# A change to a kernel

A Trainium2 kernel in raw Bass. Each change is traced through the code before it is run; then its result is given, and at the end why.

## The inputs

From the reference program:

~~~python
D_MODEL = 2048
BATCH = 1
SEQ = 256
DEPTH = 2
N_MIXERS = 4
N_REPEAT = max(DEPTH // N_MIXERS, 1)
BLK = 128
NEG = -1e30
EPS = 1e-6
F32 = jnp.float32
REL_BUCKETS = 32
REL_MAX_DIST = 2048
REL_HEADS = 32
MLA_HEADS = 16
MLA_Q_RANK = 512
MLA_KV_RANK = 512
MLA_NOPE = 128
MLA_ROPE = 64
MLA_V = 128
ROPE_THETA = 10000.0
SWA_Q_HEADS = 32
SWA_KV_HEADS = 4
SWA_HEAD_DIM = 64
SWA_WINDOW = 128
DIL_HEADS = 32
DIL_HEAD_DIM = 64
DIL_PAIRS = ((128, 1), (512, 4), (2048, 16))
FOX_HEADS = 16
FOX_HEAD_DIM = 128
D_FF = 5632
CONV_WIDTH = 3
kernel_name = 'hybrid_interleaved_mla_swa_dilated_fox'
_drawn_inputs = setup_inputs
def setup_inputs(seed: int = 0) -> dict:
    key = jax.random.key(seed)
    ks = iter(jax.random.split(key, 32))
    R, D = N_REPEAT, D_MODEL
    def w(shape, fan_in):
        return jax.random.normal(next(ks), shape, F32) * fan_in ** -0.5
    def gain(shape):
        return 1.0 + 0.02 * jax.random.normal(next(ks), shape, F32)
    def small(shape, scale):
        return scale * jax.random.normal(next(ks), shape, F32)
    x = jax.random.normal(next(ks), (BATCH, SEQ, D), F32)
    offset = jax.random.randint(next(ks), (BATCH, 1), 0, 1024, dtype=jnp.int32)
    positions = offset + jnp.arange(SEQ, dtype=jnp.int32)[None, :]
    swa_qkv = (SWA_Q_HEADS + 2 * SWA_KV_HEADS) * SWA_HEAD_DIM
    return {
        'x': x,
        'positions': positions,
        'rel_bias': small((REL_BUCKETS, REL_HEADS), 0.3),
        'norm_mix': gain((DEPTH, D)),
        'norm_ffn': gain((DEPTH, D)),
        'mla_w_in': w((R, D, MLA_Q_RANK + MLA_KV_RANK + MLA_ROPE), D),
        'mla_g_q': gain((R, MLA_Q_RANK)),
        'mla_g_kv': gain((R, MLA_KV_RANK)),
        'mla_w_qb': w((R, MLA_Q_RANK, MLA_HEADS * (MLA_NOPE + MLA_ROPE)), MLA_Q_RANK),
        'mla_w_kvb': w((R, MLA_KV_RANK, MLA_HEADS * (MLA_NOPE + MLA_V)), MLA_KV_RANK),
        'mla_w_o': w((R, MLA_HEADS * MLA_V, D), MLA_HEADS * MLA_V),
        'swa_w_qkv': w((R, D, swa_qkv), D),
        'swa_b_qkv': small((R, swa_qkv), 0.02),
        'swa_sinks': small((R, SWA_Q_HEADS), 0.5),
        'swa_w_o': w((R, SWA_Q_HEADS * SWA_HEAD_DIM, D), SWA_Q_HEADS * SWA_HEAD_DIM),
        'swa_b_o': small((R, D), 0.02),
        'dil_w_qkv': w((R, D, 3 * DIL_HEADS * DIL_HEAD_DIM), D),
        'dil_w_o': w((R, DIL_HEADS * DIL_HEAD_DIM, D), DIL_HEADS * DIL_HEAD_DIM),
        'fox_w_in': w((R, D, 3 * FOX_HEADS * FOX_HEAD_DIM + FOX_HEADS), D),
        'fox_b_f': 2.0 + small((R, FOX_HEADS), 0.5),
        'fox_w_o': w((R, FOX_HEADS * FOX_HEAD_DIM, D), FOX_HEADS * FOX_HEAD_DIM),
        'ffn_w_in': w((DEPTH, D, 2 * D_FF), D),
        'ffn_conv_w': w((DEPTH, CONV_WIDTH, 2 * D_FF), CONV_WIDTH),
        'ffn_conv_b': small((DEPTH, 2 * D_FF), 0.01),
        'ffn_w_out': w((DEPTH, D_FF, D), D_FF),
        'final_norm': gain((D,)),
    }
def setup_inputs(seed=0):
    import zlib
    import numpy as np
    out = dict(_drawn_inputs(seed))
    spreads = {}
    factors = {'norm_mix': 5.507,
     'norm_ffn': 2.704,
     'mla_g_q': 8.0,
     'mla_g_kv': 8.0,
     'swa_b_qkv': 3.205,
     'swa_sinks': 31.234,
     'swa_b_o': 24.264,
     'ffn_conv_b': 5.372,
     'final_norm': 7.424}
    for name, (base, spread) in spreads.items():
        noise = np.random.default_rng([zlib.crc32(name.encode()), seed]).standard_normal(out[name].shape)
        drawn = base * np.exp(spread * noise) if base else spread * noise
        out[name] = __import__('jax').numpy.asarray(drawn.astype(out[name].dtype))
    for name, factor in factors.items():
        out[name] = (out[name] * factor).astype(out[name].dtype)
    return out
~~~

## The kernel

This version passes the check below. Parts that the changes do not touch are left out, as marked.

~~~python
import math
from contextlib import ExitStack
import numpy as np
import concourse.bass as bass
from concourse import mybir
F32 = mybir.dt.float32
F32R = mybir.dt.float32r
I32 = mybir.dt.int32
ALU = mybir.AluOpType
ACT = mybir.ActivationFunctionType
P = 128
T = 256
D = 2048
KT = D // P
FF = 5632
FT = FF // P
RANK = 512
HEADS_A, NOPE, ROPE, VDIM = 16, 128, 64, 128
HEADS_B, KV_B, DH = 32, 4, 64
# ... lines 20 to 23 left out
BUCKETS, MAX_DIST, WINDOW = 32, 2048, 128
SLOTS = 4
CH = 1024
# ... lines 27 to 29 left out
QCOLS = 2 * (NOPE + ROPE)
# ... lines 31 to 37 left out
PC_END = PC_CONVB + 2 * CT
class Phase:
    def __init__(self, chunk0, chunks, group0, groups):
        self.c0, self.n, self.g0, self.ng = chunk0, chunks, group0, groups
# ... lines 42 to 50 left out
PH, CHUNKS = phases()
# ... lines 52 to 55 left out
UNITS_A, UNITS_B = HEADS_A // 2, HEADS_B // 2
Q_AHEAD = [2 * QCOLS if 2 * k + AHEAD_2 + 1 < 2 * UNITS_A else CH for k in range(UNITS_A)]
def b_count(g):
    first = g.c if g.i is None else g.c + g.k
# ... lines 60 to 69 left out
class Lin:
    def __init__(self, c, k=0, i=None):
        self.c, self.k, self.i = c, k, i
    def __add__(self, d):
        return Lin(self.c + d, self.k, self.i)
    def __sub__(self, d):
        return self + (-d)
    def times(self, m):
        return Lin(self.c * m, self.k * m, self.i)
    def over(self, d):
        assert self.i is None or self.k % d == 0
        return Lin(self.c // d, self.k // d, self.i)
    def mod(self, d):
        assert self.i is None or self.k % d == 0
        return self.c % d
    @property
    def v(self):
        return self.c if self.i is None else self.i * self.k + self.c
def sl(n, size):
    return slice(n.v, n.v + size) if n.i is None else bass.ds(n.v, size)
def repeat(eng, start, end, body):
    if end > start:
        with eng.Fori(start, end) as i:
            body(i)
class Steps:
    def __init__(self, eng, sem):
        self.eng, self.sem, self.n, self.at = eng, sem, 0, None
# ... lines 97 to 102 left out
    def loop(self, start, end, per, body):
# ... lines 104 to 106 left out
            body(i)
            assert self.n == n0 - start * per + per, f"steps in the loop: {self.n - n0 + start * per}"
# ... lines 109 to 115 stand in the diff
    top = [(nc.sbuf_base + 63) // 64 * 64]
    def region(nbytes):
# ... lines 118 to 121 left out
    def place(name, shape, dt, at):
        return nc.alloc_sbuf_tensor_at(name, shape, dt, offset=at)
# ... lines 124 to 135 left out
    ident = new("ident", [P, P])
# ... lines 137 to 149 left out
    ra = region(KT * 2 * T * 4)
    op_in = place("op_in", [P, KT, 2, T], F32R, ra)
    yt = place("yt", [P, 2, D], F32, ra)
    gain_row = place("gain_row", [P, D], F32, ra + 2 * D * 4)
    h_blocks = [place(f"h_blocks{b}", [P, 4 * T], F32, ra + 3 * D * 4 + 4 * T * 4 * b) for b in range(2)]
    probs_t = [place("probs_t0", [P, 2, 384], F32, ra), place("probs_t1", [P, 2, 384], F32, ra + 29312)]
    scores_sb = place("scores_sb", [P, 2, 2, 384], F32, ra + 3072)
# ... lines 157 to 164 stand in the diff
    r_o = rg + 57344
    op_ffn = [place("op_ffn0", [P, FT, 2, T], F32R, rg), place("op_ffn1", [P, FT, 2, T], F32R, rg + 160)]
# ... lines 167 to 169 left out
    op_att = place("op_att", [P, KT, 2, T], F32R, r_o)
    op_lat = place("op_lat", [P, 8, 2, T], F32R, r_o)
    onehot = place("onehot", [BUCKETS + 1, 384], F32, rg + 20480)
    relb = place("relb", [BUCKETS + 1, HEADS_B], F32, rg + 22016)
    q_nope = place("q_nope", [P, HEADS_A, T], F32, rg)
    q_rope = place("q_rope", [P, UNITS_A, T], F32, rg + 16384)
    k_nope = place("k_nope", [P, HEADS_A, T], F32, rg + 24576)
    v_mla = place("v_mla", [P, 2, HEADS_A * VDIM], F32, rg + 40960)
    q_halves = place("q_halves", [P, UNITS_A, 2, T], F32R, r_o + 16384)
    x_tok = place("x_tok", [P, 2, D], F32, rg)
    diag = place("diag", [P, T], F32, r_o + 25600)
# ... lines 181 to 187 stand in the diff
    ang = place("ang", [P, T], F32, r_o + 22016)
    turn = place("turn", [P, T], F32, r_o + 23040)
    posi = place("posi", [P, T], I32, r_o + 24064)
    invf = place("invf", [P, 1], F32, r_o + 25088)
# ... lines 192 to 200 left out
    with ctx:
        ps = ctx.enter_context(nc.psum_tensor("ps", [P, 8, 512], F32))
        def sem(name):
            return ctx.enter_context(nc.semaphore(name))
# ... lines 205 to 216 left out
        rope_in = sem("rope_in")
# ... lines 218 to 225 left out
        brow_ready = sem("brow_ready")
# ... lines 227 to 231 left out
        banks_free = sem("banks_free")
# ... lines 233 to 238 left out
        dve_done = sem("dve_done")
        pool_done = sem("pool_done")
# ... lines 241 to 248 stand in the diff
        v_win_ready = sem("v_win_ready")
        k_ready = sem("k_ready")
        k_both_ready = sem("k_both_ready")
        q_win_ready = sem("q_win_ready")
# ... lines 253 to 259 stand in the diff
        exps_done = sem("exps_done")
        probs_ready = sem("probs_ready")
# ... lines 262 to 280 left out
        def _(sp):
            def x_tiles(q):
                sp.dma_start(h[:, 2 * q:2 * q + 2, :], xt[:, 2 * q * T:2 * (q + 1) * T]).then_inc(x_in[q], 16)
            def load(n, cols=CH):
                s = n.mod(SLOTS)
                if n.i is not None or n.c >= SLOTS:
                    sp.wait_ge(lo_ready, (n - (SLOTS - 1)).v)
                sp.dma_start(raw[s][:, 0:cols], weights[sl(n.times(P), P), 0:cols]).then_inc(raw_full[s], 16)
            for q in range(SLOTS):
                x_tiles(q)
                rows = slice(q * P, (q + 1) * P)
                sp.dma_start(raw[q][:, 0:COLS], weights[rows, 0:COLS]).then_inc(first_raw[q], 16)
                sp.dma_start(raw[q][:, COLS:CH], weights[rows, COLS:CH]).then_inc(raw_full[q], 16)
            x_tiles(4)
            x_tiles(5)
            sp.dma_start(ident[:, :], c_ident).then_inc(c_in, 16)
            load(Lin(SLOTS))
            x_tiles(6)
            x_tiles(7)
            load(Lin(SLOTS + 1))
# ... lines 301 to 307 stand in the diff
            sp.dma_start(relb[0:BUCKETS, :], rel_bias).then_inc(rope_in, 16)
            for k in range(4):
                half, cols = k // 2, slice(k % 2 * CH, (k % 2 + 1) * CH)
                sp.dma_start(x_tok[:, half, cols], x_rows[half * P:(half + 1) * P, cols]).then_inc(x_rows_in[half], 16)
# ... lines 312 to 318 left out
            for half in range(2):
                for ready, q in ((y_dve, 2), (y_act, 0), (y_dve, 3), (y_act, 1))[:4 - half]:
                    sp.wait_ge(ready, 2 * half + q % 2 + 1)
                    cols = slice(q * COLS, (q + 1) * COLS)
                    sp.dma_start(out[half * P:(half + 1) * P, cols], yt[:, half, cols]).then_inc(stored, 16)
            sp.wait_ge(stored, 128)
            sp.wait_ge(bias_out, 16)
        @block.tensor
        def _(pe):
            mm = nc.tensor.matmul
# ... lines 329 to 358 left out
            def banks_of(g):
                if g.i is not None or g.c >= 2:
                    pe.wait_ge(banks_free, (g - 1).v)
# ... lines 362 to 386 left out
            for g in range(2):
                for c in range(SLOTS if g == 0 else 0, 8):
# ... lines 389 to 391 left out
                    if g == 1 and c == 5:
                        pe.wait_ge(banks_free, 1)
                        pe.wait_ge(x_diag, 1)
                        mm(ps[:, 3, 0:T], ones[:, :], diag[:, :], start=True, stop=True).then_inc(norm_sum, 1)
# ... lines 396 to 405 left out
            pe.wait_ge(brow_ready, 1)
            pe.wait_ge(banks_free, 2)
# ... lines 408 to 420 stand in the diff
                for c in range(2):
                    n = k.times(2) + (ph.c0 + c)
                    s = n.mod(SLOTS)
                    pe.wait_ge(lo_ready, (n + 1).v)
                    for m in range(3):
                        for kt in range(2):
                            w = slice(kt * QCOLS + m * P, kt * QCOLS + (m + 1) * P)
                            x = op_lat[:, 2 * c + kt, :, :]
                            o = ps[:, b0 + m // 2, m % 2 * T:(m % 2 + 1) * T]
                            mm(o, w_hi[s][:, w], x[:, 0, :], start=c == 0 and kt == 0 and m != 1, stop=False)
                            mm(o, w_lo[s][:, w], x[:, 0, :], start=False, stop=False)
                            z = mm(o, w_hi[s][:, w], x[:, 1, :], start=False, stop=c == 1 and kt == 1 and m != 0)
# ... lines 433 to 470 stand in the diff
                        pe.wait_ge(maxima_done, u + u0 - 1)
                    scores(u, banks[0] + 2 * (u % 2)).then_inc(scores_done, 1)
# ... lines 473 to 490 left out
                pe.wait_ge(banks_free, inputs.g1 - 1)
# ... lines 492 to 494 left out
                pe.wait_ge(banks_free, inputs.g1)
# ... lines 496 to 505 left out
                early(2)
                value(units - 1)
# ... lines 508 to 521 stand in the diff
                    pe.wait_ge(v_ready, PH["a_kv"].ng)
                for hh in range(2):
                    v = slice((2 * u + hh) * VDIM, (2 * u + hh + 1) * VDIM)
                    mm(ps[:, bank, hh * T:(hh + 1) * T], v_mla[:, 0, v], probs_t[u % 2][:, hh, 0:T],
# ... lines 526 to 529 left out
            def early_chunk(ph, per_unit, u0):
                def chunk(c):
                    pe.wait_ge(outputs_lo, u0 + per_unit * (c + 1))
                    w_chunk(Lin(ph.c0 + c), op_att, 2 * c, c == 0, False, 4 * (ph.g0 % 2)).then_inc(chunk_used, 1)
                return chunk
            def groups(ph, op, kts, first_wait, norm=None, rs_cols=False, start=0, end=None):
                per = kts // 2
                turns = (ph.n // (2 * per)) if end is None else end
                def body(i, first=False):
                    for gi in range(2):
# ... lines 540 to 542 left out
                        b0 = banks_of(g)
                        for c in range(start if first and gi == 0 else 0, per):
                            if first and gi == 0:
                                first_wait(c)
                            w_chunk(Lin(ph.c0 + gi * per + c, 2 * per, i), op, 2 * c, c == 0, c == per - 1,
                                    b0).then_inc(chunk_used, 1)
                            if first and gi == 0 and c == 4 and norm is not None:
                                pe.wait_ge(banks_free, ph.g0)
# ... lines 551 to 563 left out
            b0 = banks_of(Lin(ph.g0))
            for c in range(8):
# ... lines 566 to 570 left out
                if c == 4:
                    pe.wait_ge(banks_free, ph.g0)
# ... lines 573 to 585 left out
            def q_chunk(n):
                g, c = PH["b_in"].g0 + (n - PH["b_in"].c0) // 8, (n - PH["b_in"].c0) % 8
                if c == 0:
                    pe.wait_ge(banks_free, {1: g - 1, 2: g - 1, 3: g - 2, 4: g - 2}[g - PH["b_in"].g0])
                narrow_chunk(n, op_in, 2 * c, c == 0, c == 7, b_banks(g))
            def out_chunk(i):
                m, c = OUT_EARLY[i]
                if c == 0:
                    pe.wait_ge(banks_free, PH["b_in"].g0 + 4 + m)
                pe.wait_ge(outputs_lo, UNITS_A + 2 * c + 2)
# ... lines 596 to 651 left out
            for gi in range(2, 4):
                b0 = banks_of(Lin(ph.g0 + gi))
# ... lines 654 to 671 left out
            for g in range(4):
                b0 = 4 * (g % 2)
# ... lines 674 to 688 left out
        def _(act):
            f = nc.scalar.activation
            def split(n, cols=CH):
# ... lines 692 to 697 left out
                f(w_hi[s][:, 0:cols], raw[s][:, 0:cols], ACT.Copy).then_inc(hi_ready, 1)
            def b_half(g, last_chunk, tiles=4):
                act.wait_ge(chunk_used, (last_chunk + 1).v)
                if g.i is not None or g.c >= 1:
                    act.wait_ge(banks_free, g.v)
                b0 = 4 * g.mod(2)
                f(half_b[:, 0:tiles, :], ps[:, b0:b0 + tiles, T:2 * T], ACT.Copy).then_inc(b_copied, 1)
            def op_high(k, dst):
                act.wait_ge(operand_in_cv, (k - (OP0["lat"] - 1)).v)
                f(dst, cv[:, :, :], ACT.Copy).then_inc(operand_hi, 1)
            def latent_root(norm, dst, bank, scale=1.0):
                act.wait_ge(norm_sum, norm + 1)
                f(dst, ps[:, bank, 0:T], ACT.Sqrt, scale=1.0 / RANK / scale ** 2).then_inc(norm_root_taken, 1)
# ... lines 711 to 717 left out
            act.dma_start(par[:, 0:P], params[:, 0:P]).then_inc(par_in, 16)
# ... lines 719 to 723 left out
            for q in range(SLOTS):
# ... lines 725 to 727 left out
                f(w_hi[q][:, 0:COLS], raw[q][:, 0:COLS], ACT.Copy).then_inc(first_hi, 1)
                x_high(2 * q + 1).then_inc(operand_hi, 1)
                act.wait_ge(raw_full[q], 16)
                f(w_hi[q][:, COLS:CH], raw[q][:, COLS:CH], ACT.Copy).then_inc(hi_ready, 1)
# ... lines 732 to 737 left out
            for c in range(AHEAD, ph.n + AHEAD_2):
# ... lines 739 to 746 left out
                if c == 16:
                    act.wait_ge(norm_sum, 1)
                    f(inv_rms[:, :], ps[:, 3, 0:T], ACT.Copy).then_inc(norm_root_taken, 1)
                    latent_root(1, rsq[:, :], 2, scale=(NOPE + ROPE) ** -0.5)
                if c == 19:
                    act.wait_ge(angle_ready, 1)
                    f(sin[:, :], sin[:, :], ACT.Sin)
                    f(cos[:, :], cos[:, :], ACT.Sin).then_inc(trig_ready, 1)
# ... lines 755 to 761 left out
                if c == 21:
                    act.wait_ge(bias_row_product, 1)
                    f(brow[:, :], ps[0:HEADS_B, 6, 0:384], ACT.Copy).then_inc(brow_ready, 1)
            ph = PH["a_q"]
            def q_group(k, cols):
                act.wait_ge(chunk_used, (k.times(2) + (ph.c0 + 2)).v)
# ... lines 768 to 778 stand in the diff
                        op_high(Lin(OP0["lat"] + 1), op_lat[:, 4:8, 0, :])
            for k in range(UNITS_A):
                q_group(Lin(k), Q_AHEAD[k])
# ... lines 782 to 811 stand in the diff
                    act.wait_ge(maxima_done, (u + u0 + 1).v)
                    for hh in range(2):
                        for q, cols in ((0, slice(0, P)), (1, slice(P, 384))):
# ... lines 815 to 818 left out
                def pt_copy(u):
# ... lines 820 to 822 left out
                    f(probs_t[u.mod(2)][:, :, :], ps[:, banks[1]:banks[1] + 2, 0:384],
                      ACT.Copy).then_inc(probs_t_copied, 1)
# ... lines 825 to 849 left out
            def residual(ph, kts, k0, second=False):
                per = kts // 2
                def body(i, t=0):
                    for j in range(2 * per):
                        split(Lin(ph.c0 + AHEAD + j + 2 * per * t, 2 * per, i))
                        gi, at = divmod(j, per)
# ... lines 856 to 861 left out
            def ffn_in(ph, layer, k0):
                def body(i):
                    for j in range(16):
                        split(Lin(ph.c0 + AHEAD + j, 16, i))
                        if j in (3, 11):
                            gi = j // 8
# ... lines 868 to 937 left out
            def scale_rows(half):
                act.wait_ge(y_rs_ready, half + 1)
                for q in range(2):
                    cols = slice(q * COLS, (q + 1) * COLS)
                    f(yt[:, half, cols], yt[:, half, cols], ACT.Copy, scale=y_rs[:, half:half + 1]).then_inc(y_act, 1)
# ... lines 943 to 962 left out
        def _(dve):
            v = nc.vector
            done = Steps(dve, dve_done)
            def split(n, cols=CH):
# ... lines 967 to 970 left out
                v.tensor_tensor(w_lo[s][:, 0:cols], raw[s][:, 0:cols], w_hi[s][:, 0:cols].bitcast(F32),
                                ALU.subtract).then_inc(lo_ready, 1)
            def spread(a, tiles):
                return bass.AP(a.tensor, a.offset, [list(a.ap[0]), [0, tiles], [1, T]])
# ... lines 975 to 982 left out
            def op_low(k, dst, hi):
                dve.wait_ge(operand_hi, (k + 1).v)
                v.tensor_tensor(dst, cv[:, :, :], hi.bitcast(F32), ALU.subtract).then_inc(operand_lo, 1)
# ... lines 986 to 993 left out
            for q in range(SLOTS):
# ... lines 995 to 998 left out
                half_low(q, slice(0, COLS)).then_inc(first_lo, 1)
# ... lines 1000 to 1002 left out
                half_low(q, slice(COLS, CH)).then_inc(lo_ready, 1)
# ... lines 1004 to 1020 left out
            def inverse(norm, dst):
                dve.wait_ge(norm_root_taken, norm + 1)
                for d in dst:
                    done(v.reciprocal(d, d))
# ... lines 1025 to 1031 stand in the diff
                done(v.tensor_scalar(ang[:, :], turn[:, :], invf[:, 0:1], None, ALU.mult))
                done.sync()
                done(v.tensor_scalar(turn[:, :], ang[:, :], 1.0 / (2 * math.pi), magic, ALU.mult, ALU.add))
# ... lines 1035 to 1044 left out
            def bounded_angles():
# ... lines 1046 to 1053 left out
                v.tensor_scalar(cos[:, :], cos[:, :], lim, -lim, ALU.min, ALU.max).then_inc(angle_ready, 1)
            def sum_banks(g, tiles, dst, src=None):
                dve.wait_ge(b_copied, b_count(g).v)
                b0 = 4 * g.mod(2)
                return v.tensor_tensor(dst, ps[:, b0:b0 + tiles, 0:T], half_b[:, 0:tiles, :], ALU.add)
            def scaled(g, tiles, dst, r):
                sum_banks(g, tiles, dst).then_inc(banks_free, 1)
                dve.wait_ge(banks_free, (g + 1).v)
                done(v.tensor_tensor(dst, dst, spread(r[:, :], tiles), ALU.mult))
                done.sync()
            def latent(g, r, gain):
                dve.wait_ge(operand_lo, OP0["lat"] + g)
                dve.wait_ge(banks_free, g + 1)
# ... lines 1067 to 1070 left out
            for c in range(AHEAD, ph.n + AHEAD_2):
                split(Lin(c), CH if c < ph.n else 2 * QCOLS)
                if c == 11:
                    sum_banks(Lin(0), 4, cg[:, :, :]).then_inc(banks_free, 1)
# ... lines 1075 to 1087 left out
                if c == 17:
                    dve.wait_ge(operand_in_cv, 1)
                    sum_banks(Lin(1), 4, cg[:, :, :]).then_inc(banks_free, 1)
                    operand(Lin(OP0["lat"]), op_lat, Lin(0))
                if c == 19:
                    sum_banks(Lin(2), 1, xk[:, :]).then_inc(banks_free, 1)
                    dve.wait_ge(banks_free, 3)
                    v.tensor_tensor(xk[:, :], xk[:, :], inv_rms[:, :], ALU.mult).then_inc(k_rope_ready, 1)
# ... lines 1096 to 1123 stand in the diff
                    latent(1, rsk, PC_GKV)
                if k == 5:
                    operand(Lin(OP0["lat"] + 1), op_lat, Lin(4))
            ph = PH["a_kv"]
            def kv_group(k, splits=True):
                g = k + ph.g0
                sum_banks(g, 2, k_nope[:, sl(k.times(2), 2), :]).then_inc(banks_free, 1)
# ... lines 1131 to 1154 stand in the diff
                    dve.wait_ge(scores_done, (u + u0 + 1).v)
                    if u.i is not None or u.c >= 2:
# ... lines 1157 to 1165 left out
                    v.tensor_scalar(neg_max[:, p, :], ri[:, p, :], -1.0, None, ALU.mult).then_inc(maxima_done, 1)
# ... lines 1167 to 1205 left out
            def add_residual(g, tile0, last_chunk, bias):
                dve.wait_ge(chunk_used, (last_chunk + 1).v)
                dve.wait_ge(banks_free, g.v)
                b0 = 4 * g.mod(2)
# ... lines 1210 to 1218 left out
                v.tensor_tensor(hh, hh, ps[:, b0:b0 + 4, T:2 * T], ALU.add).then_inc(banks_free, 1)
                dve.wait_ge(banks_free, (g + 1).v)
            def residual(ph, kts, k0, gain, bias=None, second=False):
                per = kts // 2
                turns = ph.n // (2 * per)
                def body(i, t=0):
                    for j in range(2 * per):
                        split(Lin(ph.c0 + AHEAD + j + 2 * per * t, 2 * per, i))
                        gi, at = divmod(j, per)
# ... lines 1228 to 1256 left out
            def ffn_in(ph, layer, k0):
                def body(i):
                    for j in range(16):
                        split(Lin(ph.c0 + AHEAD + j, 16, i))
                        gi = j // 8
# ... lines 1262 to 1295 left out
            b0 = 4 * (ph.g0 % 2)
# ... lines 1297 to 1416 left out
            def add_rows(g, half):
                o = ps[:, 4 * (g % 2) + half, :].rearrange("p (m t) -> p m t", m=4)
                v.tensor_tensor(rows(g, half), o, rows(g, half), ALU.add).then_inc(y_summed, 1)
            def gain_rows(g, half):
                cols = slice(g * COLS, (g + 1) * COLS)
                dve.wait_ge(y_summed, 2 * g + half + 1)
                v.tensor_tensor(yt[:, half, cols].rearrange("p (m t) -> p m t", m=4), rows(g, half),
                                gain_row[:, cols].rearrange("p (m t) -> p m t", m=4), ALU.mult).then_inc(y_gained, 1)
# ... lines 1425 to 1427 left out
            for g in range(4):
                for c in range(FT // 2):
# ... lines 1430 to 1443 left out
                    if g == 3 and c == 2:
# ... lines 1445 to 1449 left out
                        v.tensor_scalar(y_rest[:, :], y_rest[:, :], EPS, None, ALU.add).then_inc(y_rest_ready, 1)
            for half in range(2):
# ... lines 1452 to 1461 left out
                for q in range(2, 4):
                    cols = slice(q * COLS, (q + 1) * COLS)
                    v.tensor_scalar(yt[:, half, cols], yt[:, half, cols], y_rs[:, half:half + 1], None,
                                    ALU.mult).then_inc(y_dve, 1)
        @block.gpsimd
        def _(pool):
# ... lines 1468 to 1473 left out
            def squares(src, tmp, acc, more=None):
# ... lines 1475 to 1481 left out
                if more is not None:
                    pool.wait_ge(x_diag, 1)
# ... lines 1484 to 1490 stand in the diff
                pool.wait_ge(banks_free, g + 1)
                if g == 1:
                    pool.wait_ge(k_rope_ready, 1)
# ... lines 1494 to 1499 left out
            pool.dma_start(mask[:, :], c_mask).then_inc(mask_in, 16)
            pool.wait_ge(brow_ready, 2)
            pool.wait_ge(v_ready, PH["a_kv"].ng - 1)
            pool.dma_start(bias_dram, bass.AP(brow[:, :].tensor, brow[:, :].offset,
                                              [list(brow[:, :].ap[0]), [0, P], [1, 384]])).then_inc(bias_out, 16)
            def residual_squares(ph, sq0):
                def body(i):
                    for gi in range(2):
                        pool.wait_ge(banks_free, Lin(ph.g0 + gi + 1, 2, i).v)
                        squares(h[:, sl(Lin(4 * gi, 8, i), 4), :], cg[:, :, :], sqa)
                        pool.wait_ge(squares_added, Lin(sq0 + gi + 1, 2, i).v)
# ... lines 1511 to 1522 left out
            pool.dma_start(sinkc[:, :], bass.AP(swa_sinks.tensor, 0, [[0, P], [1, HEADS_B]])).then_inc(sinks_in, 16)
            pool.dma_start(bvrow, bass.AP(swa_b_v.tensor, 0, [[0, P], [1, T]])).then_inc(sinks_in, 16)
# ... lines 1525 to 1530 left out
            pool.dma_start(gain_row[:, :], bass.AP(final_gain.tensor, 0, [[0, P], [1, D]])).then_inc(gain_row_in, 16)
            for g in range(4):
# ... lines 1533 to 1536 left out
                pool.wait_ge(h_written[g], 4 * 16)
                for half in range(2):
                    rows = bass.AP(h_dram.tensor, (4 * g * T + half * P) * P, [[P, P], [T * P, 4], [1, P]])
# ... lines 1540 to 1553 stand in the diff
    mask = np.concatenate([tri, np.zeros((P, P), np.float32), tri], axis=1)
    dist = 255 - np.arange(384)
    n = np.clip(dist, 0, WINDOW - 1)
    exact = BUCKETS // 2
    big = exact + (np.log(np.maximum(n, 1) / exact) / math.log(MAX_DIST / exact) * (BUCKETS - exact)).astype(np.int32)
    bucket = np.where(n < exact, n, np.minimum(big, BUCKETS - 1))
    valid = (dist >= 0) & (dist <= WINDOW - 1)
# ... lines 1561 to 1567 stand in the diff
    nc = bacc.Bacc("TRN2", target_bir_lowering=False, num_devices=1)
    at = lambda name, *shape: np.asarray(inputs[name]).reshape(shape)
    rows = lambda *names: np.concatenate([at(n, -1, P) for n in names])
    params = np.zeros((PC_END, P), np.float32)
# ... lines 1572 to 1574 left out
    def fill(chunk, w, cols, width=COLS):
# ... lines 1576 to 1578 left out
        for j, col in enumerate(cols):
            block = w[:, col:col + width].reshape(n, per, P, width).transpose(0, 2, 1, 3).reshape(n, P, per * width)
            stream[chunk + j * n:chunk + (j + 1) * n, :, 0:per * width] = block
# ... lines 1582 to 1592 stand in the diff
    fill(PH["a_out"].c0, at("mla_w_o", HEADS_A * VDIM, D), blocks(0, 4))
    fill(PH["b_out"].c0, at("swa_w_o", HEADS_B * DH, D), blocks(0, 4))
    early = stream[PH["b_out"].c0:PH["b_out"].c0 + 16].copy()
# ... lines 1596 to 1622 left out
~~~

## The check

Each version is built for the chip and then run in the instruction-level simulator with its race detector on. The run must end, and the outputs must be finite and agree with the reference within bounds. A version can fail by a data race, a semaphore race, a deadlock, NaN or inf, wrong values, a read of memory that it has not written, or a refusal by the build. The simulator fills memory that was never written with NaN and refuses most reads of bytes that still belong to an earlier tile.

## Change 1, to the kernel above

~~~diff
--- before.py
+++ after.py
@@ -109,7 +109,7 @@
         if end > start:
             repeat(self.eng, start, end, inner)
         self.n, self.at = n0 + (end - start) * per, None
-def build(nc, xt, x_rows, final_gain, positions, rel_bias, params, weights, swa_b_v, swa_sinks, c_ident, c_rot, c_invf, c_mask,
+def build(nc, xt, x_rows, final_gain, positions, rel_bias, params, weights, swa_b_v, swa_sinks, c_ident, c_invf, c_mask,
           c_onehot, out):
     bias_dram = nc.dram_tensor("bias_rows", [HEADS_B, P, 384], F32, kind="Internal").ap()
     h_dram = nc.dram_tensor("h_rows", [KT, T, P], F32, kind="Internal").ap()
@@ -157,8 +157,8 @@
     k_halves = place("k_halves", [P, 2, T], F32R, ra + 9216)
     mask = place("mask", [P, 384], F32, ra + 19456)
     k_rope = place("k_rope", [P, T], F32, ra + 20992)
-    xr = place("xr", [P, 2, T], F32, ra + 22016)
-    xc = place("xc", [P, 2, T], F32, ra + 24064)
+    xc = place("xc", [P, 2, 2, T], F32, ra + 11264)
+    q_low = place("q_low", [P, 2, T], F32R, ra + 15360)
     xk = place("xk", [P, T], F32, ra + 26112)
     brow = place("brow", [HEADS_B, 384], F32, ra + 27136)
     rg = region(FT * 2 * T * 4 + 160)
@@ -181,7 +181,6 @@
     diag_eps = place("diag_eps", [P, T], F32, r_o + 26624)
     cos = place("cos", [P, T], F32, r_o + 16384)
     sin = place("sin", [P, T], F32, r_o + 17408)
-    rot = place("rot", [P, P], F32, r_o + 18432)
     rsq = place("rsq", [P, T], F32, r_o + 18944)
     rsk = place("rsk", [P, T], F32, r_o + 19968)
     sqb = place("sqb", [P, T], F32, r_o + 20992)
@@ -241,8 +240,7 @@
         angle_ready = sem("angle_ready")
         trig_ready = sem("trig_ready")
         k_rope_ready = sem("k_rope_ready")
-        rope_rotated = sem("rope_rotated")
-        rope_read = sem("rope_read")
+        k_turned = sem("k_turned")
         q_ready = sem("q_ready")
         q_rope_ready = sem("q_rope_ready")
         v_ready = sem("v_ready")
@@ -253,7 +251,10 @@
         nsink_ready = sem("nsink_ready")
         conv_ready = sem("conv_ready")
         silu_ready = sem("silu_ready")
+        k_hi = sem("k_hi")
+        k_lo = sem("k_lo")
         rope_hi = sem("rope_hi")
+        rope_low_made = sem("rope_low_made")
         rope_lo = sem("rope_lo")
         scores_done = sem("scores_done")
         maxima_done = sem("maxima_done")
@@ -301,7 +302,6 @@
             load(Lin(SLOTS + 2))
             load(Lin(SLOTS + 3))
             sp.dma_start(par[:, P:PC_END], params[:, P:PC_END]).then_inc(conv_in, 16)
-            sp.dma_start(rot[:, :], c_rot).then_inc(rope_in, 16)
             sp.dma_start(invf[:, :], c_invf).then_inc(rope_in, 16)
             sp.dma_start(posi[:, :], bass.AP(positions.tensor, 0, [[0, P], [1, T]])).then_inc(rope_in, 16)
             sp.dma_start(onehot[:, :], c_onehot).then_inc(rope_in, 16)
@@ -408,13 +408,6 @@
             pe.wait_ge(c_in, 16)
             mm(ps[0:HEADS_B, 6, 0:384], relb[:, :], onehot[:, :], start=True, stop=True).then_inc(bias_row_product, 1)
             ph = PH["a_q"]
-            def rotate(r, bank, src):
-                if r.i is not None or r.c >= 1:
-                    pe.wait_ge(banks_free, (r + PH["a_q"].g0).v)
-                    pe.wait_ge(rope_read, r.v)
-                else:
-                    pe.wait_ge(k_rope_ready, 1)
-                mm(ps[:, bank, 0:T], rot[:, :], src, start=True, stop=True).then_inc(rope_rotated, 1)
             def q_group(k):
                 b0 = 3 * (k + 1).mod(2)
                 pe.wait_ge(banks_free, (k + (ph.g0 - 1)).v)
@@ -433,38 +426,26 @@
                     z.then_inc(chunk_used, 1)
             pe.wait_ge(operand_lo, OP0["lat"] + 1)
             pe.wait_ge(norm_root_taken, 2)
-            q_group(Lin(0))
-            pe.wait_ge(rope_in, 5 * 16)
-            pe.wait_ge(brow_ready, 2)
-            rotate(Lin(0), 6, xk[:, :])
-            for k in range(1, UNITS_A - 1):
+            for k in range(UNITS_A):
                 q_group(Lin(k))
-                rotate(Lin(k), 6, xr[:, (k + 1) % 2, :])
                 if k == 2:
                     sum_squares(2, sqb, 7)
-            q_group(Lin(7))
-            rotate(Lin(7), 3, xr[:, 0, :])
             ph = PH["a_kv"]
             pe.wait_ge(operand_lo, OP0["lat"] + 2)
-            pe.wait_ge(rope_read, 7)
+            pe.wait_ge(brow_ready, 2)
             pe.wait_ge(norm_root_taken, 3)
             def value_columns(w, k):
                 return w[:, k * COLS:(k + 1) * COLS].rearrange("p (h c) -> p h c", h=2)[:, :, P:2 * P]
-            def kv_turn(i, first=False):
+            def kv_turn(i):
                 for gi in range(2):
                     g = Lin(ph.g0 + gi, 2, i)
-                    if first and gi == 1:
-                        pe.wait_ge(rope_read, 9)
                     b0 = banks_of(g)
                     for c in range(2):
                         n = Lin(ph.c0 + 2 * gi + c, 4, i)
                         w_chunk(n, op_lat, 4 + 2 * c, c == 0, c == 1, b0, tiles=(0, 2))
                         token_chunk(n, op_lat, 4 + 2 * c, c == 0, c == 1, b0 + 2,
                                     value_columns).then_inc(chunk_used, 1)
-                        if first and gi == 0 and c == 0:
-                            rotate(Lin(8), 3, xr[:, 1, :])
-            kv_turn(None, True)
-            repeat(pe, 1, 4, kv_turn)
+            repeat(pe, 0, 4, kv_turn)
             def attention(u0, units, scores, values, banks, inputs, early):
                 def score(u):
                     if u >= 2:
@@ -508,14 +489,18 @@
             def scores_a(u, bank):
                 if u == 0:
                     pe.wait_ge(q_ready, UNITS_A)
-                pe.wait_ge(rope_lo, u + 2)
+                    pe.wait_ge(k_lo, 1)
+                pe.wait_ge(rope_lo, u // 2 + 1)
+                blocks = ((0, P, 0), (P, T, P))
                 for hh in range(2):
-                    for q0, keys, o in ((0, P, 0), (P, T, P)):
-                        o = ps[:, bank + hh, o:o + keys]
-                        mm(o, q_nope[:, 2 * u + hh, q0:q0 + P], k_nope[:, 2 * u + hh, 0:keys], start=True, stop=False)
-                        q = q_halves[:, u, hh, q0:q0 + P]
-                        mm(o, q, k_halves[:, 0, 0:keys], start=False, stop=False)
-                        z = mm(o, q, k_halves[:, 1, 0:keys], start=False, stop=True)
+                    for q0, keys, o in blocks:
+                        mm(ps[:, bank + hh, o:o + keys], q_nope[:, 2 * u + hh, q0:q0 + P], k_nope[:, 2 * u + hh, 0:keys],
+                           start=q0 == 0, stop=False)
+                for hh in range(2):
+                    for q0, keys, o in blocks:
+                        for k in range(2):
+                            z = mm(ps[:, bank + hh, o:o + keys], q_halves[:, u, hh, q0:q0 + P], k_halves[:, k, 0:keys],
+                                   start=False, stop=q0 == P and k == 1)
                 return z
             def values_a(u, bank):
                 if u == 0:
@@ -768,11 +753,8 @@
                 b0 = 3 * (k + 1).mod(2)
                 f(q_nope[:, sl(k.times(2), 2), :], ps[:, b0, :].rearrange("p (m t) -> p m t", m=2),
                   ACT.Copy).then_inc(q_ready, 1)
-                if k.i is not None or k.c >= 2:
-                    act.wait_ge(q_rope_ready, k.v)
-                else:
-                    act.wait_ge(banks_free, (k + ph.g0).v)
-                f(xr[:, k.mod(2), :], ps[:, b0 + 1, 0:T], ACT.Copy).then_inc(banks_free, 1)
+                act.wait_ge(banks_free, (k + ph.g0).v)
+                f(q_rope[:, sl(k, 1), :], ps[:, b0 + 1, 0:T], ACT.Copy).then_inc(banks_free, 1)
                 for c in range(2):
                     split(k.times(2) + (ph.c0 + AHEAD_2 + c), cols)
                     if c == 0 and k.c == 5:
@@ -782,30 +764,35 @@
                 if k == 2:
                     latent_root(2, rsk[:, :], 7)
             ph = PH["a_kv"]
-            def kv_group(k, splits=True):
+            def kv_group(k, shift=None):
                 g = k + ph.g0
                 b0 = 4 * g.mod(2)
                 act.wait_ge(chunk_used, (k.times(2) + (ph.c0 + 2)).v)
                 f(v_mla[:, :, sl(k.times(T), T)], ps[:, b0 + 2:b0 + 4, 0:T], ACT.Copy).then_inc(v_ready, 1)
                 b_half(g, k.times(2) + (ph.c0 + 1), tiles=2)
-                if splits:
-                    for c in range(2):
+                for c in range(2):
+                    if k.c < 7:
                         split(k.times(2) + (ph.c0 + AHEAD_2 + c))
-            def rope_high(u):
-                for hh in range(2):
-                    r = slice(64 * hh, 64 * hh + 64)
-                    z = f(q_halves[r, sl(u, 1), hh, :], q_rope[r, sl(u, 1), 0:T], ACT.Copy)
-                z.then_inc(rope_hi, 1)
-            def kv_turn(k):
-                kv_group(k)
-                rope_high(k)
-            act.wait_ge(q_rope_ready, 1 + UNITS_A)
-            f(k_halves[:, 0, :], k_rope[:, :], ACT.Copy).then_inc(rope_hi, 1)
-            repeat(act, 0, 3, lambda i: [kv_turn(Lin(k, 2, i)) for k in range(2)])
-            rope_high(Lin(6))
-            rope_high(Lin(7))
-            kv_group(Lin(6))
-            kv_group(Lin(7), False)
+                    if c == 0 and shift is not None:
+                        rope_shift(shift)
+            def rope_high(pair):
+                act.wait_ge(q_rope_ready, pair + 1)
+                a = q_rope[:, 2 * pair:2 * pair + 2, :]
+                twice = bass.AP(a.tensor, a.offset, [list(a.ap[0]), [T, 2], [0, 2], [1, T]])
+                f(q_halves[:, 2 * pair:2 * pair + 2, :, :], twice, ACT.Copy).then_inc(rope_hi, 1)
+            def rope_shift(pair):
+                act.wait_ge(rope_low_made, pair + 1)
+                for r0 in range(0, P, 32):
+                    hh = r0 // 32 % 2
+                    to = r0 + 32 - 64 * hh
+                    z = f(q_halves[to:to + 32, 2 * pair:2 * pair + 2, hh, :], q_low[r0:r0 + 32, :, :].bitcast(F32), ACT.Copy)
+                z.then_inc(rope_lo, 1)
+            act.wait_ge(k_turned, 1)
+            f(k_halves[:, 0, :], k_rope[:, :], ACT.Copy).then_inc(k_hi, 1)
+            for pair in range(4):
+                rope_high(pair)
+                kv_group(Lin(2 * pair))
+                kv_group(Lin(2 * pair + 1), pair)
             def attention(u0, units, banks, out_high):
                 def exps(u):
                     p = u.mod(2)
@@ -1025,7 +1012,7 @@
                 done.sync()
             magic = 1.5 * 2.0 ** 23
             def positions_as_floats():
-                dve.wait_ge(rope_in, 5 * 16)
+                dve.wait_ge(rope_in, 4 * 16)
                 done(v.tensor_copy(turn[:, :], posi[:, :]))
                 done.sync()
             def angles():
@@ -1096,28 +1083,30 @@
             dve.wait_ge(k_rope_ready, 1)
             dve.wait_ge(trig_ready, 1)
             ph = PH["a_q"]
-            def rope_finish(r, bank, x, dst):
-                done(v.tensor_tensor(xc[:, 0, :], x, cos[:, :], ALU.mult))
-                dve.wait_ge(rope_rotated, (r + 1).v)
-                v.tensor_tensor(xc[:, 1, :], ps[:, bank, 0:T], sin[:, :], ALU.mult).then_inc(rope_read, 1)
+            def rope(x, dst, tiles):
+                done(v.tensor_tensor(xc[:, 0, 0:tiles, :], x, spread(cos[:, :], tiles), ALU.mult))
+                v.scalar_tensor_tensor(xc[0:64, 1, 0:tiles, :], x[64:128], -1.0, spread(sin[64:128, :], tiles),
+                                       ALU.mult, ALU.mult)
+                done(v.tensor_tensor(xc[64:128, 1, 0:tiles, :], x[0:64], spread(sin[0:64, :], tiles), ALU.mult))
                 done.sync()
-                dve.wait_ge(rope_read, (r + 1).v)
-                v.tensor_tensor(dst, xc[:, 0, :], xc[:, 1, :], ALU.add).then_inc(q_rope_ready, 1)
-                dve.wait_ge(q_rope_ready, (r + 1).v)
-            def q_group(k, cols, last=False):
-                if k.i is not None or k.c >= 1:
-                    dve.wait_ge(banks_free, (k + ph.g0).v)
-                if k.i is None and k.c == 0:
-                    rope_finish(k, 6, xk[:, :], k_rope[:, :])
-                else:
-                    rope_finish(k, 3 if last else 6, xr[:, (k + 1).mod(2), :], q_rope[:, sl(k - 1, 1), :])
+                return v.tensor_tensor(dst, xc[:, 0, 0:tiles, :], xc[:, 1, 0:tiles, :], ALU.add)
+            def rope_q(pair):
+                dve.wait_ge(banks_free, ph_q.g0 + 2 * pair + 2)
+                q = q_rope[:, 2 * pair:2 * pair + 2, :]
+                rope(q, q, 2).then_inc(q_rope_ready, 1)
+                dve.wait_ge(q_rope_ready, pair + 1)
+            ph_q = PH["a_q"]
+            def q_group(k, cols):
                 for c in range(2):
-                    if last and c == 1:
-                        dve.wait_ge(banks_free, (k + (ph.g0 + 1)).v)
-                        rope_finish(Lin(8), 3, xr[:, 1, :], q_rope[:, UNITS_A - 1:UNITS_A, :])
                     split(k.times(2) + (ph.c0 + AHEAD_2 + c), cols)
+                if k.c == 2:
+                    rope(xk[:, :].rearrange("p (o t) -> p o t", o=1), k_rope[:, :].rearrange("p (o t) -> p o t", o=1),
+                         1).then_inc(k_turned, 1)
+                    dve.wait_ge(k_turned, 1)
+                if k.c == 6:
+                    rope_q(0)
             for k in range(UNITS_A):
-                q_group(Lin(k), Q_AHEAD[k], last=k == UNITS_A - 1)
+                q_group(Lin(k), Q_AHEAD[k])
                 if k == 3:
                     inverse(2, [rsk[:, :]])
                 if k == 4:
@@ -1131,24 +1120,22 @@
                 if splits:
                     for c in range(2):
                         split(k.times(2) + (ph.c0 + AHEAD_2 + c))
-            def rope_low(u):
-                dve.wait_ge(rope_hi, (u + 2).v)
-                for hh in range(2):
-                    r, other = slice(64 * hh, 64 * hh + 64), slice(64 - 64 * hh, 128 - 64 * hh)
-                    z = v.tensor_tensor(q_halves[other, sl(u, 1), hh, :], q_rope[r, sl(u, 1), 0:T],
-                                        q_halves[r, sl(u, 1), hh, :].bitcast(F32), ALU.subtract)
-                z.then_inc(rope_lo, 1)
-            def kv_turn(k):
-                kv_group(k)
-                rope_low(k)
-            dve.wait_ge(rope_hi, 1)
+            def rope_low(pair):
+                dve.wait_ge(rope_hi, pair + 1)
+                if pair >= 1:
+                    dve.wait_ge(rope_lo, pair)
+                v.tensor_tensor(q_low[:, :, :], q_rope[:, 2 * pair:2 * pair + 2, :],
+                                q_halves[:, 2 * pair:2 * pair + 2, 0, :].bitcast(F32),
+                                ALU.subtract).then_inc(rope_low_made, 1)
+            dve.wait_ge(k_hi, 1)
             v.tensor_tensor(k_halves[:, 1, :], k_rope[:, :], k_halves[:, 0, :].bitcast(F32),
-                            ALU.subtract).then_inc(rope_lo, 1)
-            repeat(dve, 0, 3, lambda i: [kv_turn(Lin(k, 2, i)) for k in range(2)])
-            rope_low(Lin(6))
-            rope_low(Lin(7))
-            kv_group(Lin(6))
-            kv_group(Lin(7), False)
+                            ALU.subtract).then_inc(k_lo, 1)
+            for pair in range(4):
+                kv_group(Lin(2 * pair))
+                rope_low(pair)
+                if pair < 3:
+                    rope_q(pair + 1)
+                kv_group(Lin(2 * pair + 1), pair < 3)
             def attention(u0, units, banks, loop_steps, masked, out_low):
                 def maxes(u):
                     p, bank = u.mod(2), banks[0] + 2 * u.mod(2)
@@ -1484,7 +1471,7 @@
                     z = g_.tensor_tensor(acc[:, :], acc[:, :], more[:, :], ALU.add)
                 z.then_inc(squares_added, 1)
             pool.wait_ge(const_set, 1)
-            pool.wait_ge(rope_in, 5 * 16)
+            pool.wait_ge(rope_in, 4 * 16)
             g_.memset(relb[BUCKETS:BUCKETS + 1, :], 1.0).then_inc(brow_ready, 1)
             pool.wait_ge(brow_ready, 1)
             for g in range(2):
@@ -1540,14 +1527,7 @@
                     pool.dma_start(h[:, 4 * g:4 * g + 4, half * P:(half + 1) * P], rows).then_inc(h_rows_in[g], 16)
 def tables():
     ident = np.eye(P, dtype=np.float32)
-    rot = np.zeros((P, P), np.float32)
     half = ROPE // 2
-    for m in range(P):
-        b, r = divmod(m, ROPE)
-        if r < half:
-            rot[b * ROPE + r + half, m] = -1.0
-        else:
-            rot[b * ROPE + r - half, m] = 1.0
     invf = (np.float32(THETA) ** (-np.arange(half, dtype=np.float32) / half)).astype(np.float32)
     invf = np.tile(invf, P // half).reshape(P, 1)
     tri = np.where(np.arange(P)[None, :] <= np.arange(P)[:, None], 0.0, NEG).astype(np.float32)
@@ -1561,7 +1541,7 @@
     onehot = np.zeros((BUCKETS + 1, 384), np.float32)
     onehot[bucket[valid], np.nonzero(valid)[0]] = 1.0
     onehot[BUCKETS, ~valid] = NEG
-    return {"c_ident": ident, "c_rot": rot, "c_invf": invf, "c_mask": mask, "c_onehot": onehot}
+    return {"c_ident": ident, "c_invf": invf, "c_mask": mask, "c_onehot": onehot}
 def kernel(**inputs):
     import concourse.bacc as bacc
     from concourse.bass_utils import run_bass_kernel_spmd as run
@@ -1582,11 +1562,13 @@
         return chunk + len(cols) * n
     blocks = lambda first, count: [first + COLS * j for j in range(count)]
     w_in = at("mla_w_in", D, 2 * RANK + ROPE)
-    w_in = np.concatenate([w_in, w_in[:, 2 * RANK:]], axis=1)
+    turned = 2 * RANK + np.arange(2 * ROPE).reshape(2, 2, ROPE // 2).transpose(1, 0, 2).reshape(-1) % ROPE
+    w_in = np.concatenate([w_in[:, :2 * RANK], w_in[:, turned]], axis=1)
     c = fill(PH["a_in"].c0, w_in, blocks(0, 2))
     fill(c, w_in, [2 * RANK], 2 * ROPE)
     w = at("mla_w_qb", RANK, UNITS_A, 2, NOPE + ROPE)
-    w = np.concatenate([w[..., :NOPE].reshape(RANK, UNITS_A, 2 * NOPE), w[..., NOPE:].reshape(RANK, UNITS_A, 2 * ROPE)],
+    halves = w[..., NOPE:].reshape(RANK, UNITS_A, 2, 2, ROPE // 2).swapaxes(2, 3)
+    w = np.concatenate([w[..., :NOPE].reshape(RANK, UNITS_A, 2 * NOPE), halves.reshape(RANK, UNITS_A, 2 * ROPE)],
                        axis=2).reshape(RANK, -1)
     fill(PH["a_q"].c0, w, [QCOLS * u for u in range(UNITS_A)], QCOLS)
     fill(PH["a_kv"].c0, at("mla_w_kvb", RANK, HEADS_A * (NOPE + VDIM)), blocks(0, 8))
~~~

### Trace

1. Hunks in order.
   - `c_rot`, `rot` and its DMA are removed, and the `rope_in` thresholds go from 5*16 to 4*16.
   - `xr` is removed. `xc` is [P,2,2,T] at ra+11264, and `q_low` is new at ra+15360.
   - Semaphores: `rope_rotated` and `rope_read` go; `k_turned`, `k_hi`, `k_lo`, `rope_low_made` come.
   - PE: `rotate` goes, and with it banks 6 and 3. The `brow_ready` 2 wait moves to a_kv. `scores_a` gets new start/stop flags and waits.
   - ACT: `q_group` copies into `q_rope`. `rope_high(pair)` and `rope_shift(pair)` write `q_halves` between kv groups.
   - DVE: `rope` reads `cos`/`sin` and writes `xc`. `rope_q(0)` sits in a_q, `rope_q(1..3)` in a_kv, and `rope_low` writes `q_low`.
   - Host: rotation table removed; columns of `mla_w_in` and `mla_w_qb` reordered.

2. `rope_in`: the remaining DMAs are invf, posi, onehot and relb, so 4*16 = 64. Both printed waits were changed to that full sum.

3. ra bytes. `k_halves` is 9216..11264. `xc` is 2*2*256*4 = 4096 bytes, 11264..15360. `q_low` is 2048 bytes, 15360..17408. `mask` starts at 19456, and `scores_sb` ends at 9216. `op_in` covers all of it, but the first `xc` write is at k=2 of a_q, after the a_in bank sums. No collision among the printed names.

4. `q_rope` is now written by ACT at rg+16384, 1024 bytes a unit. Unit 4 lies on `onehot` (rg+20480), and units 5 and 6 on `relb`. The matmul that reads them precedes the q groups on PE, and ACT has waited on `bias_row_product` at c=21. That closes the reuse.

5. Operands of `rope`. `x[64:128]` with `sin[64:128]` both start in quadrant 2, and `x[0:64]` with `sin[0:64]` both in quadrant 0, so the two-SBUF-input hazard does not arise. Each op has at most two tensor inputs. The writes to `xc` are followed by `done.sync()` or by the same step's increment. The `scalar_tensor_tensor` has no increment, but the next `done(...)` op follows it on the same strict FIFO, whose printed wait is `done.sync()`. Nothing printed suggests a refusal by the build.

6. `scores_a` flags. Per bank, the q0=0 block has `start=True` and clears the bank's bits. The q0=P block writes columns 128..383 without start: bits are clear, so it overwrites. Later matmuls accumulate. The Trainium skill's PSUM page states that start clears the whole bank's bits, and only one start per bank remains.

7. Rotation values. Column order per unit is first halves of both heads (partitions 0..63), then second halves (64..127). The first half needs x1*cos − x2*sin, and `xc[0:64,1]` = −x[64:128]*sin. The second needs x2*cos + x1*sin, and it gets that. Angles repeat every 32 partitions, so `sin[64:128]` equals `sin[0:64]`.

8. Head split. Head 0 owns partitions 0..31 and 64..95; head 1 owns 32..63 and 96..127. `rope_shift`: r0=0 gives hh=0, to=32; r0=32 gives hh=1, to=0; r0=64 gives hh=0, to=96; r0=96 gives hh=1, to=64. Each low part replaces the other head's high part, beside the same K half. That is consistent.

9. Now the memory of `q_halves`. `q_halves = place("q_halves", [P, UNITS_A, 2, T], F32R, r_o + 16384)`: 2048 bytes a unit. Pair 0 occupies r_o+16384..20480. `cos` is at r_o+16384..17408 and `sin` at r_o+17408..18432. So unit 0, hh=0 is exactly `cos`, and unit 0, hh=1 is exactly `sin`. Are the tables dead when pair 0 is written?

10. Formerly they were: ACT had `act.wait_ge(q_rope_ready, 1 + UNITS_A)` before any write of `q_halves`, so every rotation was over. That wait is removed. Now `rope_high(0)` waits only for `q_rope_ready` 1, which `rope_q(0)` gives at k=6, and for `k_turned` 1. It then writes `q_halves[:, 0:2, :, :]` over both tables.

11. DVE in a_kv, pair 0: `kv_group(0)`, `rope_low(0)` (waits `rope_hi` 1, increments `rope_low_made`), then `rope_q(1)`. `rope_q(1)` reads `cos[:, :]` and `sin`. By `rope_hi` 1 those bytes hold query highs, so units 2 and 3 get rotated by query values: certainly wrong. `rope_q(2)` and `rope_q(3)` do the same.

12. Is it also unordered? ACT runs `kv_group(1)` with shift=0: after one split, `rope_shift(0)` waits `rope_low_made` 1 and writes `q_halves[32:64, 0:2, 0, :]`, which includes `cos` on partitions 32..63, and the `sin` bytes through hh=1. DVE reads the same bytes in `rope_q(1)`, which is issued after that increment. What could hold `rope_shift(0)` until `rope_q(1)` ends? Its `chunk_used` wait is for the a_kv chunks c0..c0+3. `b_half` waits `banks_free` g, raised by `kv_group(0)` before `rope_low(0)`. Splits feeding chunks c0..c0+3 lie AHEAD_2 ahead; the split's own waits are left out, but DVE's next split increment after `rope_q(1)` belongs to `kv_group(1)`, for the same chunks that ACT splits alongside, and DVE's low part of a chunk needs ACT's high part first. On ACT, `q_rope_ready` 2 is awaited only in `rope_high(1)`, after `rope_shift(0)`. No printed edge orders DVE's reads against ACT's writes.

13. The other places. Bank 6 for the bias row: PE waits `brow_ready` 2 before a_kv uses banks 4..7, and q groups use 0, 1, 3 and 4. `q_low` reuse: `rope_low(1)` waits `rope_lo` 1, given by the last op of `rope_shift(0)`. `rope_lo` u//2+1 covers the pair of each unit, and `k_lo` covers `k_halves`. No deadlock cycle: `rope_high(1)` waits on `rope_q(1)`, which precedes DVE's `kv_group(1)` and needs `banks_free` ph_q.g0+4, already met.

14. Weighing. Two faults share one cause, tables under `q_halves` that are still read. The values are wrong for units 2..7, seen only at the output comparison. The unordered pair, `rope_shift(0)` writing `cos`/`sin` against `rope_q(1)` reading them, is met while the kernel runs with the race detector on. The forecast is a data race first, with wrong values behind it.

Verdict before the run: it fails with a data race (chance of passing: 3 in 100).

### Result

The version read memory that it had not written, or went out of bounds.

~~~text
RuntimeError: Attempt to read data for sbuf tensor cos_113 (id: 70) accessed memory that's potentially conflicting with
  - q_halves_109 (line 123, 
~~~

## Trying a fix

Steps 9 to 11 found this: the refused read of `cos_113` is `rope_q(1)`, and `q_halves_109` is pair 0's write over it; the message is cut after "(line 123, ". The tables need bytes outside `q_halves`, free only after a_in: the removed `xr` at ra+22016.

~~~diff
--- before.py
+++ after.py
@@ -160,4 +160,6 @@
     xc = place("xc", [P, 2, 2, T], F32, ra + 11264)
     q_low = place("q_low", [P, 2, T], F32R, ra + 15360)
+    cos_kept = place("cos_kept", [P, T], F32, ra + 22016)
+    sin_kept = place("sin_kept", [P, T], F32, ra + 23040)
     xk = place("xk", [P, T], F32, ra + 26112)
     brow = place("brow", [HEADS_B, 384], F32, ra + 27136)
@@ -1083,10 +1085,13 @@
             dve.wait_ge(k_rope_ready, 1)
             dve.wait_ge(trig_ready, 1)
+            done(v.tensor_copy(cos_kept[:, :], cos[:, :]))
+            done(v.tensor_copy(sin_kept[:, :], sin[:, :]))
+            done.sync()
             ph = PH["a_q"]
             def rope(x, dst, tiles):
-                done(v.tensor_tensor(xc[:, 0, 0:tiles, :], x, spread(cos[:, :], tiles), ALU.mult))
-                v.scalar_tensor_tensor(xc[0:64, 1, 0:tiles, :], x[64:128], -1.0, spread(sin[64:128, :], tiles),
+                done(v.tensor_tensor(xc[:, 0, 0:tiles, :], x, spread(cos_kept[:, :], tiles), ALU.mult))
+                v.scalar_tensor_tensor(xc[0:64, 1, 0:tiles, :], x[64:128], -1.0, spread(sin_kept[64:128, :], tiles),
                                        ALU.mult, ALU.mult)
-                done(v.tensor_tensor(xc[64:128, 1, 0:tiles, :], x[0:64], spread(sin[0:64, :], tiles), ALU.mult))
+                done(v.tensor_tensor(xc[64:128, 1, 0:tiles, :], x[0:64], spread(sin_kept[0:64, :], tiles), ALU.mult))
                 done.sync()
                 return v.tensor_tensor(dst, xc[:, 0, 0:tiles, :], xc[:, 1, 0:tiles, :], ALU.add)
~~~

The copies end before `q_rope_ready` 1, which ACT awaits before writing `q_halves`, so every rotation reads untouched tables. They start after the a_in bank sums, when `op_in` is dead, and fill 22016..24064, between `k_rope` and `xk`. Two more `done` steps stand outside any loop. What could still fail is the part of the change that the stopped run never reached: the head split, the score flags, or a hidden ordering. Chance of passing: 84 in 100.

The patched version passed the check.

The run bears out that reading the copies removes the refused read; the patched version was not run on a chip. This cures the fault and keeps the overlap of rotations with a_kv. It costs two DVE copies and 2048 bytes of ra, held until `rope_q(3)` has read them. "The tables need bytes outside `q_halves`" overstates: holding `rope_high(0)` until `q_rope_ready` 4 would also order the reads, but, in ACT's printed order, only with `rope_q(1)` to `rope_q(3)` moved ahead of `kv_group(0)`, and so of `rope_low(0)`, on DVE. In the printed order that wait alone would deadlock, because `kv_group(0)` and `rope_low(0)` stand before them on DVE: `kv_group(0)` waits for the `b_copied` of ACT's `kv_group(0)`, which comes after `rope_high(0)`, and `rope_low(0)` waits for `rope_hi` 1, which `rope_high(0)` gives. No run isolates the shift-against-read overlap.

## Why change 1 failed

The deciding rule is the check's own: most reads of bytes that now belong to another tensor are refused. Before the change, `act.wait_ge(q_rope_ready, 1 + UNITS_A)` protected these bytes, because it put all nine rotations before the first write of `q_halves`.

A chip would be harmed: the semaphore chain puts the overwrite before the read, so units 2..7 would be rotated by query values (not run).

The trace in hindsight. Steps 9 to 11 reached the cause, but step 14 chose the wrong class. It ranked "The unordered pair, `rope_shift(0)` writing `cos`/`sin`" first. Step 11 had already shown an ordered overwrite: `dve.wait_ge(rope_hi, pair + 1)` comes before the read in `rope_q(1)`. That read meets bytes of `q_halves` on every schedule, and its refusal is what the run reported. Step 14 also assumed that the wrong values would be seen only at the output, although the check is stated to refuse most reads of bytes that still belong to an earlier tile.

Step 4 miscounted. `onehot` spans rg+20480..22016, so it lies in units 4 and 5; `relb` starts at rg+22016, inside unit 5 only (21504..22528), and unit 6 is clear of it.

The second fault of step 12, the shift against the table reads, was not reported by a run, and it rests on the printed waits alone, since those of ACT's `split` are left out. It is absent from the patched version, because the rotations read `cos_kept` and `sin_kept`, which `rope_shift` does not write.

To carry over. When a change removes a wait that covered every reader of overlaid tables, list the byte ranges of the new writes against reads still to come. If a semaphore orders the overwrite before such a read, forecast the refused read ahead of a possible race.
